# A change to a kernel

A Trainium2 kernel in raw Bass. Each change is traced through the code before it is run; then its result is given, and at the end why.

## The inputs

From the reference program:

~~~python
D_MODEL = 1024
BATCH = 1
SEQ = 256
DEPTH = 1
HEAD_DIM = 64
RWKV_HEADS = 6
RWKV_W = RWKV_HEADS * HEAD_DIM
D_DECAY_LORA = 64
D_AAA_LORA = 64
D_GATE_LORA = 128
RWKV_SPLITS = (RWKV_W, RWKV_W, RWKV_W, D_DECAY_LORA, D_AAA_LORA, D_GATE_LORA)
RWKV_COLS = sum(RWKV_SPLITS)
GN_EPS = 64e-5
NSA_Q_HEADS = 6
NSA_KV_GROUPS = 2
NSA_Q_PER_KV = NSA_Q_HEADS // NSA_KV_GROUPS
NSA_W = NSA_Q_HEADS * HEAD_DIM
NSA_KV_W = NSA_KV_GROUPS * HEAD_DIM
NSA_N_BRANCH = 3
NSA_SPLITS = (NSA_W,) + (NSA_KV_W,) * 6 + (NSA_Q_HEADS * NSA_N_BRANCH,)
NSA_COLS = sum(NSA_SPLITS)
CMP_LEN = 32
CMP_STRIDE = 16
CMP_HIDDEN = 128
SEL_LEN = 64
SEL_TOPK = 16
WINDOW = 512
Q_BLOCK = 64
FORCED_BONUS = 1e3
NEG_INF = -1e30
S5_GROUPS = 16
S5_CH = 16
S5_W = S5_GROUPS * S5_CH
S5_STATE = 64
DT_MIN = 0.001
DT_MAX = 0.1
D_MIX = RWKV_W + NSA_W + S5_W
N_IN = RWKV_COLS + NSA_COLS + S5_W
D_FF = 2816
CONV_W = 3
PLE_DIM = 256
NORM_EPS = 1e-6
DEPTH_2 = 2
N_POOL_LAYERS = DEPTH_2 // 2
ATTN_BLOCK = 128
def setup_inputs(seed=0):
    out = dict(first_inputs(seed))
    for name, value in second_inputs(seed + 1).items():
        if name != "x":
            out[name + "_2"] = value
    return out
def setup_inputs(seed=0):
    import zlib
    import numpy as np
    out = dict(_drawn_inputs(seed))
    spreads = {}
    factors = {'post_mix_norm': 3.738,
     'pre_ffn_norm': 3.498,
     'post_ffn_norm': 4.765,
     'rw_k_k': 7.73,
     'rw_k_a': 4.228,
     'rw_gn_w': 4.828,
     'rw_gn_b': 4.522,
     'cmp_pe_k': 64.0,
     'cmp_pe_v': 8.0,
     's5_lam_re': 64.0,
     's5_lam_im': 25.6,
     's5_log_dt': 26.544,
     's5_b_re': 36.896,
     's5_b_im': 35.752,
     's5_c_re': 36.808,
     's5_c_im': 36.28,
     'conv_b': 3.578,
     'ple_norm': 8.0,
     'ada_b_2': 3.27,
     'norm1_g_2': 7.089,
     'norm2_g_2': 4.892,
     'pool_scale_2': 3.654,
     'kv_norm_g_2': 8.0,
     'kv_ada_b_2': 8.0,
     'ffn_conv_b_2': 8.0}
    for name, (base, spread) in spreads.items():
        noise = np.random.default_rng([zlib.crc32(name.encode()), seed]).standard_normal(out[name].shape)
        drawn = base * np.exp(spread * noise) if base else spread * noise
        out[name] = __import__('jax').numpy.asarray(drawn.astype(out[name].dtype))
    for name, factor in factors.items():
        out[name] = (out[name] * factor).astype(out[name].dtype)
    return out
~~~

## The kernel

This version passes the check below. Parts that the changes do not touch are left out, as marked.

~~~python
import itertools
import math
from contextlib import ExitStack
import concourse.bass as bass
from concourse import mybir
F32 = mybir.dt.float32
F32R = mybir.dt.float32r
ALU = mybir.AluOpType
ACT = mybir.ActivationFunctionType
AX = mybir.AxisListType
P = 128
T = 256
D = 1024
KT = D // P
FF = 2816
FT = FF // P
HD = 64
BANKS = 8
SLOTS = 6
SLOT = 2048
# ... lines 21 to 50 left out
    def settle(self):
        for signal, value in self.open.values():
            self.eng.wait_ge(signal, value)
        self.open = {}
def two_block_kernel(nc, a, out):
    ctx = ExitStack()
    with ctx:
        sems = {}
        def sem(name):
            if name not in sems:
                sems[name] = ctx.enter_context(nc.semaphore(name))
            return sems[name]
# ... lines 63 to 82 left out
        sums = late[:, 0:512]
        cond_pad = shaped(late[:, 512:1016], KT, 63)
        row_pick = late[:, 2788:2816]
        cdist = shaped(sb("cdist", 30), 2, NCMP)
        cbias = shaped(sb("cbias", 180), 2, 6, NCMP)
        block3 = sb("block3", 3)
        block2 = sb("block2", 2)
        row_ok = sb("row_ok", 2)
        par = sb("par", 6 * P + 8)
        dt_rows = sb("dt_rows", 2)
        dt_wide = sb("dt_wide", P)
        drv = sb("drv", 32)
        cond = sb("cond", KT)
        first_gain = sb("first_gain", KT)
        gain_rows = sb("gain_rows", P, KT)
        mod = sb("mod", 112)
        gsc = sb("gsc", 40)
        pT = shaped(sb("pT", 2 * T), 2, T)
        h = shaped(sb("h", KT * T), KT, T)
        rs = sb("rs", 16)
        gn_small = shaped(sb("gn_small", 24), 2, 3, 2, 2)
        HN, ARENA0, ARENA = SLOTS * SLOT, SLOTS * SLOT + 2 * KT * T, 27520
        def place(name, off, dtype, *dims):
            with ExitStack() as brief:
                if off:
                    brief.enter_context(nc.sbuf_tensor(name + "_offset", [P, off], F32))
                flat = brief.enter_context(nc.sbuf_tensor(name, [P, math.prod(dims)], dtype))
            return shaped(flat, *dims)
        ring = place("ring", 0, F32, SLOTS, SLOT)
        ring_lo = place("ring_lo", 0, F32R, SLOTS, SLOT)
        hn = place("hn", HN, F32, KT, T)
        hn_lo = place("hn_lo", HN, F32R, KT, T)
        hn_hi = place("hn_hi", HN + KT * T, F32R, KT, T)
        hn_pair = place("hn_pair", HN, F32R, KT, 2, T)
        up_lo, up_hi = hn_pair[:, :, 0, :], hn_pair[:, :, 1, :]
        h_last = place("h_last", HN + KT * T, F32, KT, T)
        arena = place("arena", ARENA0, F32, 1, ARENA)[:, 0, :]
        def at(off, *dims):
            n = math.prod(dims)
            assert off + n <= ARENA, (off, dims)
            flat = arena[:, off:off + n]
            return flat if len(dims) == 1 else shaped(flat, *dims)
        def parts(name, off, *dims):
            assert off + math.prod(dims) <= ARENA
            return place(name, ARENA0 + off, F32R, *dims)
        banks = ctx.enter_context(nc.psum_tensor("banks", [P, BANKS, 512], F32))
        xtok = at(0, 2, D)
        stage = at(2048, 6, P)
        ptok = at(2816, 2, T)
        zs = at(0, RW_TILES, T)
        kcs = at(2816, 4, T)
        kd = at(3840, 4, T)
        qT = at(4864, 3, T)
        vtok = at(5632, 2, T)
        gate = at(6144, 2, 18)
        uT = at(6208, 2, T)
        lora_w = at(6720, 384)
        g2_w = at(7104, 384)
        cw2 = at(7488, 3, HD)
        M0 = 7680
        tabC, tabS = at(M0, 8, T), at(M0 + 2048, 8, T)
        BT = at(M0 + 4096, 2, 2, P)
        CT = at(M0 + 4608, 2, 2, P)
        wglu = at(M0 + 5120, 2, 512)
# ... lines 147 to 172 left out
        TM = [[at(M0 + 768 * i, 2, 3, P) for i in range(6)] + [at(M0 + 15360 + 768 * i, 2, 3, P) for i in range(3)],
              [at(o, 2, 3, P) for o in (2816, 3584, 4352, 5664, 6432, M0 + 17664, M0 + 18432)] +
              [place("hn_a", HN, F32, 2, 3, P), place("hn_b", HN + KT * T, F32, 2, 3, P)]]
# ... lines 176 to 178 left out
        AM = [at(M0 + 10752, 3, 2, P), place("am_1", HN + KT * T, F32, 3, 2, P)]
# ... lines 180 to 186 left out
        act = at(0, FT, T)
        act_pair = parts("act_pair", 6656, FT, 2, T)
        act_parts = [(parts("act_lo", 0, FT, T), parts("act_hi", 13312, FT, T))] + \
# ... lines 190 to 193 left out
        assert 13312 + FT * T <= HI0
        ct = at(5632, 2, 2, T)
# ... lines 196 to 213 left out
        wide_sb = at(12800, T)
# ... lines 215 to 266 left out
        def kmaj(w, c0, c1, k0=0, k1=KT):
            return w.rearrange("(k p) n -> p k n", p=P)[:, k0:k1, c0:c1]
# ... lines 269 to 309 left out
        for f in range(3):
            for i in range(11):
                for x, nm in enumerate(("ug", "uu")):
                    chunk_src[nm, f, i] = k256(ffn_up[f], 11 * x + i)
                    split.add((nm, f, i))
            for m in range(4):
                for i in range(3):
                    chunk_src["down", f, m, i] = k256(ffn_down[f], m, 8 * i, min(8 * i + 8, FT))
# ... lines 318 to 351 left out
        def given_back(job):
# ... lines 353 to 362 left out
            if job[0] == "ug" and job[1] == 0:
                return sem("act_split"), job[2] + 1
            if job[0] == "uu" and job[1] > 0:
                return sem("act_split"), FT * job[1] + job[2] + 1
# ... lines 367 to 373 left out
        def half_no(x, f, j):
            return 2 * (FT - 2) * (f - 1) + 4 * (j // 2 - 1) + 2 * x + j % 2 + 1
# ... lines 376 to 392 left out
        conv_base = [0, 2 * FT, 3 * FT]
# ... lines 394 to 404 left out
        def _(pe):
# ... lines 406 to 447 left out
            def chunk(key):
                if key not in begun:
# ... lines 450 to 453 left out
                    elif key in early:
                        pe.wait_ge(sem("early_lo"), early.index(key))
                    elif key in split:
# ... lines 457 to 468 left out
            def mm(o, l, r, start=True, stop=True, **k):
                return nc.tensor.matmul(o, l, r, start=start, stop=stop, **k)
            def close(ins, jobs=1):
                ins.then_inc(psum_ready, jobs)
            def turn(job, pieces):
                b, off = opened(job), 0
                for src in pieces:
                    n, m = src.shape[0], src.shape[1]
                    last = nc.tensor.transpose(b[0:m, off:off + n], src, ident[0:n, 0:n])
                    off += n
                close(last)
            def tile(job, key, c0, rhs, part=0, kts=KT, m=P, first=None, n=T):
                b = opened(job)
                w = chunk(key)[part]
                for k in range(kts):
                    if first:
                        first(k)
                    l = w[:, k, c0:c0 + m]
                    last = mm(b[0:m, 0:n], l, rhs[:, k, :], start=(k == 0), stop=(k == kts - 1))
                close(last)
            def three_passes(o, w, x, start, stop):
                (w_lo, w_hi), (x_lo, x_hi) = w, x
                mm(o, w_hi, x_hi, start=start, stop=False)
                mm(o, w_hi, x_lo, start=False, stop=False)
                return mm(o, w_lo, x_hi, start=False, stop=stop)
            def two_passes(b, ks, pair, high, start, stop, ready=None):
                for n, ((_, w_hi), k) in enumerate(ks):
                    if ready is not None:
                        ready(k)
                    mm(b, w_hi, pair(k), start=(start and n == 0), stop=False, skip_group_check=True)
                for n, ((w_lo, _), k) in enumerate(ks):
                    last = mm(b[:, T:2 * T], w_lo, high(k), start=False, stop=(stop and n == len(ks) - 1),
                              skip_group_check=True)
                return last
            def paired_tile(job, key, c0):
                b = opened(job)
                w = chunk(key)
                last = two_passes(b, [([v[:, k, c0:c0 + P] for v in w], k) for k in range(KT)],
                                  lambda k: hn_pair[:, k, :, :], lambda k: up_hi[:, k, :], True, True)
                close(last)
            def split_tile(job, key, c0, x, m=P):
                b = opened(job)
                w = chunk(key)
                for k in range(KT):
                    last = three_passes(b[0:m, 0:T], [v[:, k, c0:c0 + m] for v in w], [v[:, k, :] for v in x],
                                        k == 0, k == KT - 1)
                close(last)
            def split_rows(job, outs, key, x):
                b = opened(job)
                w = chunk(key)
                for cols_, cut in outs:
                    for k in range(KT):
                        last = three_passes(b[:, cols_], [v[:, k, cut] for v in x], [v[:, k, :] for v in w],
                                            k == 0, k == KT - 1)
                close(last)
            def steadied(o, n):
                for _ in range(n):
                    mm(o[:, 0:T], steady[:, :], steady[:, :].unsqueeze(1).broadcast_to([P, 2, P]))
            def first_tiles(rnd, jobs, x, ks=tuple(range(KT)), ms=None, norm=None, idle=0):
                low, high = x
                todo = []
                if norm is not None:
                    b_ms = opened(("ms", norm[0]))
                for job, key, c0 in jobs:
                    b = opened(job)[:, 0:T]
                    todo.append((b, [v[:, :, c0:c0 + P] for v in chunk(key)]))
                steadied(todo[0][0], idle)
                for n, k in enumerate(ks):
                    pe.wait_ge(sem("x_high"), KT * (rnd + 1) + n + 1)
                    for b, (w_lo, w_hi) in todo:
# ... lines 539 to 550 left out
            def mean_square_of(i, b, sq, ks):
                for k in ks:
                    if i == 2:
                        pe.wait_ge(sem("squares_summed"), 1)
                    elif i in SUMMED and k == 0:
                        copied(("acc", i))
                    elif i in SUMMED:
                        pe.wait_ge(sem("squares"), square_base[i] + k + 1)
                    elif k % 2 == 0 or k == KT - 1:
# ... lines 560 to 649 left out
            xz = (hn_lo, hn_hi)
            zt = [(("rw", i) if i < 11 else ("q", i - 11), ("in", i // 2), 128 * (i % 2)) for i in range(14)]
            todo = []
            for job, key, c0 in zt[:2]:
                b = opened(job)[:, 0:T]
                todo.append((b, [v[:, :, c0:c0 + P] for v in chunk(key)]))
            for k in range(KT):
                pe.wait_ge(sem("x_high"), k + 1)
                for b, (_, w_hi) in todo:
                    mm(b, w_hi[:, k, :], hn_hi[:, k, :], start=(k == 0), stop=False)
            for k in range(KT):
                pe.wait_ge(sem("x_split"), k + 1)
                for b, (_, w_hi) in todo:
                    mm(b, w_hi[:, k, :], hn_lo[:, k, :], start=False, stop=False)
            pe.wait_ge(sem("first_lo"), 1)
            for b, (w_lo, _) in todo:
                for k in range(KT):
                    last = mm(b, w_lo[:, k, :], hn_hi[:, k, :], start=False, stop=(k == KT - 1))
# ... lines 668 to 776 left out
            def compressed_values():
                for s in range(2):
                    pe.wait_ge(sem("cmp_probs"), s + 1)
                    turn(("ct", s), [csc[:, s, 3 * g:3 * g + 3, :].rearrange("p a b -> p (a b)") for g in range(2)])
                copied(("vc",))
                for s in range(2):
                    copied(("ct", s))
# ... lines 784 to 796 left out
            for j in range(8):
# ... lines 798 to 801 left out
                elif j == 1:
                    copied(("cmq",))
                    turn(("cmph",), [chid])
                elif j == 2:
                    compressed_keys()
                elif j == 3:
# ... lines 808 to 811 left out
                elif j >= 5:
# ... lines 813 to 818 left out
            for i in range(3, 12):
# ... lines 820 to 830 left out
                elif i == 7:
# ... lines 832 to 838 left out
                elif i == 8:
# ... lines 840 to 843 left out
                elif i == 10:
# ... lines 845 to 901 left out
            def blocks(s):
# ... lines 903 to 905 left out
                heads = [(opened(("H", s, r)), q) for r, q in quarters]
                for c in range(3):
                    for b, q in heads:
                        mm(b[:, c * P:c * P + P], tok4[s][q, 1, c, :], AU[s][q, c, 1, :], stop=False)
                    for b, q in heads:
                        last = mm(b[:, c * P:c * P + P], tok4[s][q, 2, c, :], tok4[s][q, 3, c, :], start=False)
                close(last, len(heads))
# ... lines 913 to 963 left out
            for name, lw, rw, _add, _dst in INV:
# ... lines 965 to 967 left out
                elif name == "Ya":
                    tokens_out(0, (2, 3))
                elif name == "Yb":
                    gram("MT", 0)
                elif name in ("T8", "T16"):
# ... lines 973 to 1029 left out
                    numbered(("xs", i, x), kept[x])
                numbered(("wd", i), kept[3])
                pe.wait_ge(sem("rs_small"), NORM_ORDER.index(i) + 1)
                for s in range(2):
                    last = mm(banks[:, kept[3], s * P:s * P + P], rs_of(i)[:, 2 + s:3 + s].broadcast_to([P, P]), ident[:, :])
                close(last, 4)
                return kept
            projection(0, "out", "out", (hn_lo, hn_hi), (1, sqb), (3, 4, 5, 6, 7, 0, 1, 2))
            ple(2)
            kept = spread_kept(1)
            down_used = [0]
            def last_turn(s, k):
                pe.wait_ge(sem("h_gained"), k + 1)
                o = P * (k % 4)
                return nc.tensor.transpose(last_banks[s, k // 4][:, o:o + P], h_last[:, k, s * P:s * P + P], ident[:, :])
            last_banks = {}
            def ffn(f, first, ms):
                act_lo, act_hi = act_parts[f]
                tiles = [((nm, f, 2 * i + x), (nm, f, i), 128 * x) for i in range(FT // 2) for nm in ("ug", "uu")
                         for x in range(2)]
                begin = 4 if f else 3
                first_tiles(first, tiles[:begin], (up_lo, up_hi) if f else (hn_lo, hn_hi), norm=None if f else (2, sqb), idle=8 if f else 0)
                if f == 0:
                    for bank in kept:
                        held.remove(bank)
                    turn_of[0] = kept[0]
                    spread(2, False)
                    ada_columns()
                for t in tiles[begin:]:
                    if f:
                        paired_tile(*t)
                    else:
                        split_tile(*t, (hn_lo, hn_hi))
                for m in range(4):
                    if f == 0 and m == 2:
                        b = opened(("ms", 4))
                        pe.wait_ge(sem("eb_sum"), 1)
                        for s in range(2):
                            last = mm(b[:, s:s + 1], hn[:, 0, s * P:s * P + P], ones_mean[:, 0:1], start=(s == 0),
                                      skip_group_check=True)
                        close(last)
                    if f == 0 and m == 3:
                        spread(4, False)
                    if m == 0:
                        gathered(ms[0])
                    outs = [opened(("down", f, 2 * m + i)) for i in range(2)]
                    if m == 3:
                        current_job = current[0]
                        b_ms = opened(("ms", ms[0]))
                        current[0] = current_job
                    for c in range(3):
                        key = ("down", f, m, c)
                        w = chunk(key)
                        n = chunk_src[key][0].shape[1]
                        for i in range(2):
                            def act_ready(t):
                                if m == 0 and i == 0:
                                    pe.wait_ge(sem("act_split"), FT * f + t + 1)
                            cut = slice(i * P, i * P + P)
                            if f and 2 * m + i < 7:
                                last = two_passes(outs[i], [([v[:, k, cut] for v in w], 8 * c + k) for k in range(n)],
                                                  lambda t: act_pair[:, t, :, :], lambda t: act_hi[:, t, :], c == 0, c == 2,
                                                  act_ready)
                            else:
                                for k in range(n):
                                    t = 8 * c + k
                                    act_ready(t)
                                    last = three_passes(outs[i][:, 0:T], [v[:, k, cut] for v in w],
                                                        (act_lo[:, t, :], act_hi[:, t, :]), t == 0, t == FT - 1)
# ... lines 1099 to 1128 left out
            projection(2, "pg", "pleg", (hn_lo, hn_hi), (5, sqb), idle=13)
# ... lines 1130 to 1151 left out
            first_tiles(3, tiles[:4], (hn_lo, hn_hi), idle=9)
            split_tile(*tiles[4], (hn_lo, hn_hi))
            pe.wait_ge(sem("bands_ready"), 1)
            grouped(0)
            split_tile(*tiles[5], (hn_lo, hn_hi))
            grouped(1)
            pooled(0)
            split_tile(*tiles[6], (hn_lo, hn_hi))
            pooled(1)
            grouped(2)
            split_tile(*tiles[7], (hn_lo, hn_hi))
# ... lines 1163 to 1167 left out
            def keys(c, br, i):
                key, off = (("kv", 4 * br), 128 * i) if c == 0 else (("kv", 4 * br + c, i), 0)
                split_tile(("dk", c, br, i), key, off, (hn_lo, hn_hi))
# ... lines 1171 to 1173 left out
            def values(c, s):
                b = opened(("dv", c, 0, s))
                w = chunk(("kv", 12 + c))
                for k in range(KT):
                    last = three_passes(b[:, 0:T], [v[:, k, s * P:s * P + P] for v in (hn_lo, hn_hi)],
                                        [v[:, k, :] for v in w], k == 0, k == KT - 1)
                close(last)
            def wide_values(c):
                wide = []
                for x in range(2):
                    key = ("kvw", c, x)
                    for s in range(2):
# ... lines 1186 to 1188 left out
                        for k in range(4):
                            last = three_passes(banks[:, wide[s], :],
                                                [v[:, 4 * x + k, s * P:s * P + P] for v in (hn_lo, hn_hi)],
# ... lines 1192 to 1198 left out
                            used_at[key] = len(job_no)
                        chunk_used[key] = (psum_ready, used_at[key] + 1)
                        yield
            def projections(c):
                for br in range(3):
                    yield keys(c, br, 0)
                for br in range(3):
                    yield queries(c, br, 0)
                yield from wide_values(c)
                for s in range(2):
                    yield values(c, s)
                for br in range(3):
                    yield keys(c, br, 1)
                for br in range(3):
                    yield queries(c, br, 1)
            def dil_scores(i):
                hp, s = i // 2, i % 2
                c, y, nk = hp // 2, hp % 2, P * (s + 1)
                if s == 0:
                    for br in range(3):
                        copied(("dk", c, br, y))
                        copied(("dq", c, br, y))
                heads = [opened(("da", i, x)) for x in range(2)]
                for x, b in enumerate(heads):
                    q = slice(64 * x, 64 * x + 64)
                    keys = dk[q, c % 2, y, :] if s else shaped(dk[q, c % 2, y, :], 4, HD)[:, :, 0:32]
                    mm(b[:, 0:nk], dq[q, c % 2, y, s * P:s * P + P], keys)
                for br in (1, 2):
                    for r in range(4):
                        for x, b in enumerate(heads):
                            q, o = slice(64 * x, 64 * x + 64), nk + HD * (br - 1)
                            last = mm(b[32 * r:32 * r + 32, o:o + HD],
                                      dq[q, c % 2, 2 * br + y, s * P + 32 * r:s * P + 32 * r + 32],
                                      dk[q, c % 2, 2 * br + y, HD * r:HD * r + HD], tile_position=(64 * x, 32 * r))
                close(last, 2)
            def dil_turn(i):
                s = i % 2
                for x in range(2):
                    pe.wait_ge(sem("dil_probs"), 2 * i + x + 1)
                    b = opened(("dp", i, x, 0))
                    for k in range(s + 2):
                        last = nc.tensor.transpose(b[:, k * P:k * P + P], dsc[s][:, x, k * P:k * P + P], ident[:, :])
                    close(last)
            def dil_values(i):
                hp, s = i // 2, i % 2
                c = hp // 2
                for x in range(2):
                    copied(("dp", i, x, 0))
                if i % 4 == 0:
                    for br in (0, 1):
                        for x in range(2):
                            copied(("dv", c, br, x))
                b = opened(("dy", i))
                for kt in range(s + 1):
                    for x in range(2):
                        col_ = HD * (2 * (hp % 2) + x)
                        near = dv_near[:, c % 2, kt, :] if s else dv_first[:, c % 2, :]
                        last = mm(b[64 * x:64 * x + 64, 0:P], near[:, col_:col_ + HD], dpt[s][x][:, kt, :],
                                  start=(kt == 0), stop=False, skip_group_check=True)
                for r in range(4):
                    for x in range(2):
                        col_ = HD * (2 * (hp % 2) + x)
                        last = mm(b[64 * x:64 * x + 64, 32 * r:32 * r + 32], dv_far[:, c % 2, r, col_:col_ + HD],
# ... lines 1262 to 1268 left out
            first_tiles(6, [(("dk", 0, br, i), ("kv", 4 * br), 128 * i) for br in range(2) for i in range(2)],
                        (hn_lo, hn_hi), idle=8)
# ... lines 1271 to 1282 left out
            def out_passes(m, bank, ks):
                w = chunk(("do", m // 2))
                cut = slice(128 * (m % 2), 128 * (m % 2) + 128)
                for k in ks:
                    last = three_passes(banks[:, bank, 0:T], [v[:, k, cut] for v in w], (hn_lo[:, k, :], hn_hi[:, k, :]),
# ... lines 1288 to 1322 left out
            split_tile(("dw", 6), ("do", 3), 0, (hn_lo, hn_hi))
            last_tile(("dw", 7), ("do", 3), (hn_lo, hn_hi), (8, hn2))
            ffn(2, 9, (9, hn))
        def taker(eng):
            def take(job):
                eng.wait_ge(psum_ready, job_no[job] + 1)
                return bank_of(job)
# ... lines 1330 to 1379 left out
        def _(pool):
# ... lines 1381 to 1502 left out
            def attention_low(ks):
                for k in ks:
                    pool.wait_ge(sem("x_high"), KT * 9 + k + 1)
                    led.emit(g.tensor_tensor(hn_lo[:, k, :], attn[:, k, :], hn_hi[:, k, :].bitcast(F32), ALU.subtract),
                             sem("x_split"))
            order = sorted(split_no, key=split_no.get)
            first_up = split_no["ug", 0, 1] + 1
# ... lines 1510 to 1517 left out
            for n, (l, sc, gn) in enumerate(((0, 1, cols("norm1", 8)), (0, 4, cols("norm2", 8)), (2, 1, cols("kv_norm", 8)),
                                             (1, 1, cols("norm1", 8, 8)))):
                c0 = 48 * l + 8 * sc
                led.emit(g.tensor_scalar(gsc[:, 8 * n:8 * n + 8], mod[:, c0:c0 + 8], 1.0, None, ALU.add))
# ... lines 1522 to 1541 left out
        def _(dve):
# ... lines 1543 to 1563 left out
            def take(job):
                modulation_before(job)
                return take0(job)
# ... lines 1567 to 1569 left out
            def tt(o, x, y, op, signal=None, value=None):
                led.emit(v.tensor_tensor(o, x, y, op), signal, value)
# ... lines 1572 to 1644 left out
            scaled_parts(0, lambda k: first_gain[:, k:k + 1], -1, hn_hi, hn_lo, sem("x_scaled"),
# ... lines 1646 to 1808 left out
            def turned_probs():
                for s in range(2):
                    b = take(("ct", s))
                    copy(cpt[s][0:96, :, :], shaped(b[0:96, 0:T], 2, P), *freed(("ct", s)))
            s5_in(0)
            for j in range(8):
# ... lines 1815 to 1828 left out
                elif j == 4:
# ... lines 1830 to 1842 left out
                elif j > 4:
# ... lines 1844 to 1849 left out
            for i in range(3, 12):
# ... lines 1851 to 1861 left out
                elif i == 6:
# ... lines 1863 to 1876 left out
                elif i == 7:
# ... lines 1878 to 1885 left out
                elif i == 8:
# ... lines 1887 to 1891 left out
                elif i == 9:
# ... lines 1893 to 1907 left out
                elif i == 10:
# ... lines 1909 to 1952 left out
            for k in range(3, 8):
                low_part(k - 3, hn_lo[:, k, :], hn[:, k, :], hn_hi[:, k, :])
# ... lines 1955 to 2016 left out
            for c in range(3):
                low_part(5 + c, hn_lo[:, c, :], gw[c], hn_hi[:, c, :])
# ... lines 2019 to 2037 left out
            def ffn(f):
                act_lo, act_hi = act_parts[f]
                W0, B0, n = (row0["conv_w"], row0["conv_b"], 44) if f == 0 else \
                    (row0["fconv_w"] + 66 * (f - 1), row0["fconv_b"] + 22 * (f - 1), 22)
                def in_psum(j):
                    return bank_of(("ug", f, j))[:, T:2 * T] if f == 0 else bank_of(("uu", f, j))[:, 0:T]
                def joined(x, j):
                    b = take((("ug", "uu")[x], f, j))
                    dve.wait_ge(sem("half_copied"), half_no(x, f, j))
                    tt(b[:, 0:T], b[:, T:2 * T], ct[:, j % 2, 1, :], ADD, sem("half_joined"))
                def product(j):
                    u = j % 2
                    if f and j > 1:
                        joined(1, j)
                        settle()
                    dve.wait_ge(sem("gate_act"), FT * f + j + 1)
                    if f:
                        take(("uu", f, j))
                    else:
                        placed(("uu", f, j))
                    other, y = ct[:, u, 1 if f == 0 else 0, :], in_psum(j)
                    tt(act_hi[:, j, :], other, y, MUL)
                    tt(y, other, y, MUL, sem("act_ready"))
                def act_low(j):
                    dve.wait_ge(sem("act_ready"), FT * f + j + 1)
                    tt(act_lo[:, j, :], in_psum(j), act_hi[:, j, :].bitcast(F32), SUB, sem("act_split"))
                def convolved(x, j, between=None):
                    nm = ("ug", "uu")[x]
                    b = take((nm, f, j))
                    if f and j > 1:
                        joined(x, j)
                    if f == 0:
                        tt(b[:, 0:T], b[:, 0:T], wide_sb, MUL, sem("normed"))
                        if between is not None:
                            act_low(between)
                    dve.wait_ge(sem("conv_own"), conv_base[f] + (4 * (j // 2) + 2 * x + j % 2 if f == 0 else j) + 1)
                    t = ct[:, j % 2, x, :]
                    w = W0 + 22 * x + j
                    stt(t[:, 1:T], b[:, 0:T - 1], par[:, w + n:w + n + 1], t[:, 1:T], MUL, ADD)
                    first_tap = led.count["dve_own"]
                    if f and between is not None:
                        act_low(between)
                    dve.wait_ge(sem("dve_own"), first_tap)
                    stt(t[:, 2:T], b[:, 0:T - 2], par[:, w:w + 1], t[:, 2:T], MUL, ADD,
                        *((sem("conv_done"),) if f == 0 and x == 0 else freed((nm, f, j))))
                if f == 0:
                    dve.wait_ge(*freed(("wd", 2)))
                for j in range(0, FT, 2):
                    convolved(0, j, j - 1 if j else None)
                    convolved(0, j + 1)
                    if f == 0:
                        convolved(1, j)
                    product(j)
                    if f == 0:
                        convolved(1, j + 1, j)
                    else:
                        act_low(j)
                    product(j + 1)
                    if f == j == 0:
                        modulation_before(("uu", 0, 2))
                act_low(FT - 1)
                if f:
                    for m in range(8):
                        b = take(("down", f, m))
                        if m < 7:
# ... lines 2103 to 2111 left out
            add_normed_split(1, "post_mix", yb, 1, hn_hi, hn_lo, "pre_ffn")
# ... lines 2113 to 2154 left out
            add_normed_split(3, "post_ffn", yb, 2, hn_hi, hn_lo)
# ... lines 2156 to 2171 left out
            modulated(5, 0, 3, hn_lo, hn_hi, 0)
# ... lines 2173 to 2194 left out
            modulated(6, 1, 5, up_lo, up_hi, 24)
            ffn(1)
            settle()
            wide, _ = modulated(7, 2, 6, hn_lo, hn_hi, 96, residues=True)
# ... lines 2199 to 2239 left out
            for m in (6, 7):
                low_part(64 + m, hn_lo[:, m, :], attn[:, m, :], hn_hi[:, m, :])
# ... lines 2242 to 2247 left out
            modulated(8, 4, 9, up_lo, up_hi, 72)
# ... lines 2249 to 2258 left out
        def _(act_):
# ... lines 2260 to 2263 left out
            def af(o, x, func=ACT.Identity, signal=None, value=None, **k):
                led.emit(nc.scalar.activation(o, x, func, **k), signal, value)
            def sums_before(job):
                while sum_jobs and job_no[sum_jobs[0]] < job_no[job]:
                    aj = sum_jobs.pop(0)
                    af(late_sums if aj[1] else sums, take0(aj), ACT.Identity, *freed(aj))
# ... lines 2270 to 2272 left out
            def reach(job, limit=99):
                sums_before(job)
                while high_done[0] < len(split_order) and limit:
# ... lines 2276 to 2292 left out
                    af(high, raw, ACT.Identity, sem("hi_ready"))
                    high_done[0] += 1
            def take(job):
                reach(job)
                return take0(job)
# ... lines 2298 to 2300 left out
            def high_part(x_hi, x, **k):
                af(x_hi, x, ACT.Identity, sem("x_high"), **k)
# ... lines 2303 to 2330 left out
            af(h[:, 6:8, :], shaped(b, 2, T), ACT.Identity, *freed(("xT", 3)))
            def early_high(c):
# ... lines 2333 to 2336 left out
                af(high, raw, ACT.Identity, sem("early_hi"))
            early_high(0)
            high_parts(0, 0, hn_hi)
# ... lines 2340 to 2350 left out
            def rw(i):
                b = take(("rw", i))
                af(zs[:, i, :], b[:, 0:T], ACT.Identity, sem("shift_own"), scale=omm(i))
            def q_(i):
                b = take(("q", i))
                af(qT[:, i, :], b[:, 0:T], ACT.Identity, *freed(("q", i)), scale=0.125)
            def vtok_(s):
                b = take(("vtok", s))
                af(vtok[:, s, :], b[:, 0:T], ACT.Identity, *freed(("vtok", s)))
            def kc_(i):
                b = take(("kc", i))
                for g in range(2):
                    group = b[64 * g:64 * g + 64, :]
                    af(kcs[0:64, 2 * i + g, :], group[:, 0:T])
                    af(kcs[64:128, 2 * i + g, 0:T - 1], group[:, 1:T], ACT.Identity,
                       *(freed(("kc", i)) if g else (None, None)))
            def kd_(i):
                b = take(("kd", i))
                for g in range(2):
                    for x in range(2):
                        af(kd[64 * x:64 * x + 64, 2 * i + g, :], b[64 * g:64 * g + 64, 0:T], ACT.Identity,
                           *(freed(("kd", i)) if g == x == 1 else (None, None)))
            def u_(i):
                b = take(("u", i))
                af(uT[:, i, :], b[:, 0:T], ACT.Identity, *freed(("u", i)))
# ... lines 2376 to 2392 left out
            for i in range(4):
                q = slice(32 * i, 32 * i + NCMP)
                af(chid[q, :], b[q, 0:P], ACT.Identity, *(freed(("cmq",)) if i == 3 else (None, None)))
# ... lines 2396 to 2400 left out
            af(kcT[:, :, :], shaped(b[:, 0:30], 2, NCMP), ACT.Identity, *freed(("kcT",)))
# ... lines 2402 to 2413 left out
            def nsa_copy(i):
# ... lines 2415 to 2418 left out
                af(npt[:, u].rearrange("p (a b) c -> p a b c", a=2)[:, :, 0:s + 1, :],
                   shaped(b, 2, 2, P)[:, :, 0:s + 1, :], ACT.Identity, *freed(("np", i)))
            nsa_exp(0)
            for i in range(12):
# ... lines 2423 to 2431 left out
                elif i == 5:
# ... lines 2433 to 2435 left out
                elif i == 6:
# ... lines 2437 to 2439 left out
                elif i == 7:
# ... lines 2441 to 2443 left out
                    for c in range(3):
                        b = take(("gp", c))
                        af(W[10][:, c, :], b[:, 0:T], ACT.Identity, *freed(("gp", c)))
# ... lines 2447 to 2451 left out
                elif i == 8:
# ... lines 2453 to 2455 left out
            for c in range(3):
                b = take(("oT", c))
                high_part(hn_hi[:, 3 + c, :], b[:, 0:T])
                af(hn[:, 3 + c, :], b[:, 0:T], ACT.Identity, *freed(("oT", c)))
            for m in range(2):
                gone(("glu", m))
                high_part(hn_hi[:, 6 + m, :], hn[:, 6 + m, :])
            for s in range(2):
                for p in range(2):
                    act_.wait_ge(sem("tri_first"), 2 * s + p + 1)
                    b = take(("L", s, p))
                    af(TM[s][3][:, p], shaped(b[:, 0:384], 3, P), ACT.Identity, *freed(("L", s, p)))
            def tokens_out(s, xs):
                for x in xs:
                    b = take(("tk", s, x))
                    o = AM[s][:, :, 0, :] if x == 0 else tok4[s][:, x]
                    af(o, shaped(b[:, 0:384], 3, P), ACT.Identity, *freed(("tk", s, x)))
            for name, _l, _r, add, dst_ in INV:
                if add is None:
                    for s in range(2):
                        b = take((name, s, 1))
                        af(tmat(s, dst_)[:, 1], shaped(b[:, 0:384], 3, P), ACT.Identity, *freed((name, s, 1)))
                if name in ("Y1", "Ya"):
                    tokens_out(0, (0, 1) if name == "Y1" else (2, 3))
            def solved(s):
                b = take(("au", s, 1))
                af(AU[s][:, :, :, HD:P], shaped(b[:, 0:384], 3, 2, HD), ACT.Identity, *freed(("au", s, 1)))
            def outputs(s):
                b = take(("ol", s))
                af(zs[:, 0:3, s * P:s * P + P], shaped(b[:, 0:384], 3, P), ACT.Identity, *freed(("ol", s)))
# ... lines 2486 to 2491 left out
            def ple(m):
                b = take0(("pl", m))
                af(eb[:, m, :], b[:, 0:T], ACT.Identity, *freed(("pl", m)))
            for c in range(3):
                af(zs[:, 3 + c, :], take0(("gm", c))[:, 0:T], ACT.Square, sem("gn_sq"))
            for c in range(3):
                af(zs[:, c, :], bank_of(("gm", c))[:, 0:T], ACT.Identity, *freed(("gm", c)))
            sqrt_table()
            b = take0(("gv",))
            af(gn_small[:, 0].rearrange("p a b c -> p (a b c)"), b[:, 0:12], ACT.Sqrt, *freed(("gv",)), bias=gn_eps_col)
            for m in (0, 1, 4, 5, 6, 7):
                ple(m)
            reach(("gw", 2), 1)
            for c in range(3):
                act_.wait_ge(sem("mix_rw"), c + 1)
                high_part(hn_hi[:, c, :], bank_of(("gw", c))[:, 0:T])
            def out_squares(i, jobs, y, k0=0):
                sqrt_table()
                for k, job in enumerate(jobs, k0):
                    b = take(job) if k < 7 else take0(job)
                    o = sqb[:, k, :] if k else take0(("acc", i))[:, 0:T]
                    af(o, b[:, 0:T], ACT.Square, sem("squares"))
                    af(y[:, k, :], b[:, 0:T], ACT.Identity, *freed(job))
            def modulate(i, n, high, sh, slots=None):
                high_parts(i, n, high, lambda k: mod[:, sh + k:sh + k + 1], slots)
            def ffn(f):
                act_lo, act_hi = act_parts[f]
                W0, B0, n = (row0["conv_w"], row0["conv_b"], 44) if f == 0 else \
                    (row0["fconv_w"] + 66 * (f - 1), row0["fconv_b"] + 22 * (f - 1), 22)
                def own(x, j):
                    if f == 0:
                        if j or x:
                            reach((("ug", "uu")[x], f, j))
                        act_.wait_ge(sem("normed"), 4 * (j // 2) + 2 * x + j % 2 + 1)
                        b = bank_of((("ug", "uu")[x], f, j))
                    else:
                        b = take(("ug", f, j))
                        if j > 1:
                            act_.wait_ge(sem("half_joined"), half_no(x, f, j))
                    if j >= 2:
                        act_.wait_ge(sem("act_ready" if x or f else "gate_act"), FT * f + j - 1)
                    w, bc = W0 + 2 * n + 22 * x + j, B0 + 22 * x + j
                    af(ct[:, j % 2, x, :], b[:, 0:T], ACT.Identity, sem("conv_own"), scale=par[:, w:w + 1],
                       bias=par[:, bc:bc + 1])
                def gated(j):
                    if f or j:
                        reach(("uu", f, j))
                    t = ct[:, j % 2, 0, :]
                    if f == 0:
                        act_.wait_ge(sem("conv_done"), j + 1)
                        af(bank_of(("ug", f, j))[:, T:2 * T], t, ACT.Gelu_apprx_tanh, sem("gate_act"))
                    else:
                        act_.wait_ge(*freed(("ug", f, j)))
                        af(t, t, ACT.Silu, sem("gate_act"))
                def half_copy(x, j):
                    b = take((("ug", "uu")[x], f, j))
                    if x == 0 and j > 3:
                        act_.wait_ge(sem("half_joined"), half_no(1, f, j - 2))
                    af(ct[:, j % 2, 1, :], b[:, 0:T], ACT.Identity, sem("half_copied"))
                for j in range(0, FT, 2):
                    paired = f and j
                    if paired:
                        half_copy(0, j)
                    own(0, j)
                    if paired:
                        half_copy(0, j + 1)
                        gated(j)
                    own(0, j + 1)
                    if paired:
                        half_copy(1, j)
                    else:
                        gated(j)
                    if f == 0:
                        own(1, j)
                    gated(j + 1)
                    if paired:
                        half_copy(1, j + 1)
                    if f == 0:
                        own(1, j + 1)
            out_squares(1, [("out", m) for m in range(8)], yb)
            root(1)
            ple(2)
            x = norm_slots(1)
            for k in range(KT):
                if k == 0:
                    ple(3)
                act_.wait_ge(sem("h_ready"), k + 1)
                high_part(hn_hi[:, k, :], x[k % 3], scale=col("pre_ffn", k))
                af(sqb[:, k, :], x[k % 3], ACT.Square, sem("squares"))
                af(h[:, k, :], x[k % 3], ACT.Identity, sem("h_copied"))
            reach(("ms", 2), 1)
            root(2)
            settle()
            af(drv[:, 21:22], eps_col, ACT.Gelu_apprx_tanh)
            af(wide_sb, take0(("wd", 2))[:, 0:T], ACT.Identity, *freed(("wd", 2)))
            ffn(0)
            act_.wait_ge(psum_ready, job_no["uu", 0, FT - 1] + 1)
            for k in range(0, KT, 2):
                af(hn[:, k:k + 2, :], eb[:, k:k + 2, :], ACT.Square, sem("eb_squares"))
            out_squares(3, [("down", 0, m) for m in range(4)], yb)
            root(4)
            out_squares(3, [("down", 0, m) for m in range(4, 8)], yb, 4)
            root(3)
            x = norm_slots(3)
            for k in range(KT):
                act_.wait_ge(sem("h_ready"), 8 + k + 1)
                high_part(hn_hi[:, k, :], x[k % 3])
                af(h[:, k, :], x[k % 3], ACT.Identity, sem("h_copied"))
            def gate_square(k):
                act_.wait_ge(sem("h_ready"), 2 * KT + k + 1)
# ... lines 2602 to 2612 left out
            modulate(5, 1, hn_hi, 0)
            def pool_in(m):
                b = take(("pi", m))
                af(pu[:, m, :], b[:, 0:T], ACT.Identity, *freed(("pi", m)))
            def grouped(gq):
                b = take(("pv", gq, 0))
                af(pv[:, 0, gq * T:gq * T + T], b[:, 0:T], ACT.Identity, *freed(("pv", gq, 0)))
            def pooled(m):
                b = take(("pp", m))
                high_part(eT_hi[:, m, :], b[:, 0:T], scale=col("pool_scale", m))
                af(b[:, T:2 * T], b[:, 0:T], ACT.Identity, sem("pp_scaled"), scale=col("pool_scale", m))
# ... lines 2624 to 2642 left out
            modulate(6, 2, up_hi, 24)
# ... lines 2644 to 2646 left out
            modulate(7, 3, hn_hi, 96)
            reach(("dk", 0, 0, 0))
            modulate(7, 4, hn2_hi, 48, second_slots)
            def keys_out(c, br, i):
                b = take(("dk", c, br, i))
                af(dk[:, c % 2, 2 * br + i, :], b[:, 0:T], ACT.Identity, *freed(("dk", c, br, i)))
            def values_out(c, s):
# ... lines 2654 to 2656 left out
                af(dv_near[:, c % 2, s, :], b[:, 0:T], ACT.Identity, *freed(("dv", c, 0, s)))
            def wide_values_out(c):
                for s in range(-2, 2):
                    if s >= 0:
                        b = take(("dv", c, 1, s))
                        for br in range(2):
                            for r in range(2):
                                af(dv_far[64 * br:64 * br + 64, c % 2, 2 * s + r, :],
                                   b[64 * r:64 * r + 64, T * br:T * br + T], ACT.Identity,
                                   *(freed(("dv", c, 1, s)) if br == r == 1 else (None, None)))
                    yield
            def queries_out(c, br, i):
                b = take0(("dq", c, br, i)) if (c, i) == (3, 1) else take(("dq", c, br, i))
                af(shaped(dq[:, c % 2, 2 * br + i, :], 2, 4, 32), query_order(b[:, 0:T], 2), ACT.Identity, *freed(("dq", c, br, i)), scale=0.125)
# ... lines 2671 to 2700 left out
            def attention_high(ks):
                for k in ks:
                    for s in range(2):
                        act_.wait_ge(*freed(("dy", 2 * k + s)))
                    high_part(hn_hi[:, k, :], attn[:, k, :])
# ... lines 2706 to 2708 left out
            for i in range(16):
                if i >= 2:
                    act_.wait_ge(psum_ready, job_no["dy", i - 2] + 1)
                for x in range(2):
                    b = take(("dp", i, x, 0)) if 0 < i < 12 else take0(("dp", i, x, 0))
                    n = 2 + i % 2
                    af(dpt[i % 2][x][:, 0:n, :], shaped(b[:, 0:n * P], n, P), ACT.Identity, *freed(("dp", i, x, 0)))
# ... lines 2716 to 2729 left out
            modulate(8, 5, up_hi, 72)
            ffn(2)
            sqrt_table()
            for k in range(KT):
# ... lines 2734 to 2736 left out
                af(h_last[:, k, :], h[:, k, :], ACT.Identity, sem("h_gained"), scale=col("final", k))
            root(9)
            act_.wait_ge(sem("rs_small"), NORM_ORDER.index(9) + 1)
            for x in range(2):
                b = take0(("fin", 1, x))
                af(outt[:, 1, 512 * x:512 * x + 512], b, ACT.Identity, *freed(("fin", 1, x)), scale=rs_of(9)[:, 3:4])
# ... lines 2743 to 2764 left out
~~~

## The check

Each version is built for the chip and then run in the instruction-level simulator with its race detector on. The run must end, and the outputs must be finite and agree with the reference within bounds. A version can fail by a data race, a semaphore race, a deadlock, NaN or inf, wrong values, a read of memory that it has not written, or a refusal by the build. The simulator fills memory that was never written with NaN and refuses most reads of bytes that still belong to an earlier tile.

## Change 1, to the kernel above

~~~diff
--- before.py
+++ after.py
@@ -1227,7 +1227,7 @@
                     for r in range(4):
                         for x, b in enumerate(heads):
                             q, o = slice(64 * x, 64 * x + 64), nk + HD * (br - 1)
-                            last = mm(b[32 * r:32 * r + 32, o:o + HD],
+                            last = mm(heads[0][32 * r:32 * r + 32, o:o + HD],
                                       dq[q, c % 2, 2 * br + y, s * P + 32 * r:s * P + 32 * r + 32],
                                       dk[q, c % 2, 2 * br + y, HD * r:HD * r + HD], tile_position=(64 * x, 32 * r))
                 close(last, 2)
~~~

### Trace

1. The single hunk is in `dil_scores(i)`, inside the loop over `br in (1, 2)`, `r in range(4)` and `x, b in enumerate(heads)`. The matmul destination changes from `b[32 * r:32 * r + 32, o:o + HD]` to `heads[0][32 * r:32 * r + 32, o:o + HD]`. It touches the PSUM banks of jobs `("da", i, 0)` and `("da", i, 1)`. Operands, `tile_position=(64 * x, 32 * r)` and `close(last, 2)` are unchanged.

2. Shapes for i=0: hp=0, s=0, c=0, y=0, nk=128. For br=1, `o = 128 + 64*0 = 128`, so columns 128..191; for br=2, 192..255. For i=1 (s=1, nk=256) the columns are 256..319 and 320..383. For i=15: hp=7, s=1, c=3, y=1, nk=256, the same columns. The width of 512 is never exceeded, and the output start partition 32r agrees with the column tile 32r. The operands are the same as before, so legality of shape is unchanged.

3. Writes by hand for i=0, br=1, r=0. x=0: q=0..63, output `heads[0][0:32, 128:192]`, row tile 0. x=1: q=64..127, output `heads[0][0:32, 128:192]`, row tile 64. Both go through `mm`, whose defaults are `start=True, stop=True`. The Trainium skill's PSUM page states that a first matmul clears the written bits and overwrites its output elements, so if the two run in order the second head's far scores replace the first head's in bank 0.

4. What remains in bank 1: only the near scores, `mm(b[:, 0:nk], ...)`, columns 0..127 for i=0. Columns 128..255 of `heads[1]` are not written by this job. They hold whatever the bank's previous job left, or nothing if no job ever wrote there. With many jobs before this one, rotating over eight 512-column banks, earlier wide jobs such as `("dv", c, 1, s)` or down tiles at `b[:, T:2*T]` have written the columns, so NaN from untouched memory is improbable.

5. Who reads bank 1's far columns? The softmax readers of `("da", i, x)` lie in omitted lines. The printed `dil_turn` transposes `dsc[s][:, x, k*P:k*P+P]` for k in range(s+2), that is 256 columns for s=0 and 384 for s=1, for each x. So both heads' probabilities cover nk+128 columns, and `dil_values` multiplies `dv_far` by them. Bank 1's stale far columns therefore take part in head 1, and head 0 uses head 1's far scores. Finite wrong values follow if nothing stops the run earlier.

6. Does a bank conflict come first? The question is whether two TensorE writes from different row tiles into one bank and quadrant overlap. x=0 uses row tile 0 and x=1 row tile 64, a 64-row tiling, alternating with no wait between them. In the passing code, x picks the bank: row tile 0 writes `heads[0]`, row tile 64 writes `heads[1]`. The change puts both into `heads[0]`, in the same quadrant 32r and the same columns.

7. The Trainium skill's PSUM page says different row tiles cannot access the same bank at the same time, that software must synchronise them, and that two such writes into one bank and quadrant raise a collision. The TensorE page says matmuls on distinct row groups run concurrently, with starts about 4 ns apart. Nothing orders the pair: no `wait_ge` or semaphore stands between x=0 and x=1. Issue order alone does not keep the accesses apart.

8. Is the same pattern present in passing code? `dil_values` writes `b[64 * x:64 * x + 64, 0:P]` with both x into one bank, from `dpt[s][x][:, kt, :]` over 128 rows; there x selects disjoint columns of the array and partitions, not different row tiles. `blocks(s)` writes each quarter's `heads` bank with its own q. So printed row-tiled pairs keep one bank per row tile, as `heads` does here, which fits a rule the check enforces.

9. Semaphores: `close(last, 2)` still increments `psum_ready` by two, `last` is still the final matmul (br=2, r=3, x=1), and matmuls complete in program order. No count moves, so a deadlock is excluded.

10. Weighing: wrong values are certain from steps 3 to 5 if execution reaches the end. The unsynchronised same-bank writes from different row tiles occur at the first `dil_scores(0)`, before any output is compared, and a race detector with PSUM bank conflicts in its scope meets them first. Whether the simulator's detector models row-tile conflicts is not shown; if it does not, the run finishes with finite wrong values. The forecast is a data race, with wrong values as the nearest alternative.

Verdict before the run: it fails with a data race (chance of passing: 2 in 100).

### Result

The version failed with a data race.

~~~text
PsumBankConflict: PSUM bank conflict (core 0): PE WRITE(banks) and the earlier PE WRITE(banks) both use PSUM bank 2, partitions 0-31, and nothing orders them: the earlier instruction is PE instruction #5508 and engine PE is only synchronized with PE instructions through #5481. PSUM collision: two Tensor Engine matmuls from different row tiles (stationary operands at SBUF partitions 0 and 64, tiling mode 64x32) write the same PSUM bank quadrant (partitions 0-31 and 0-31) without ordering. The PE array runs different row tiles of one tiling mode concurrently; on trn2 this is NRT error 1004 (PSUM_COLLISION) at 4 or more fp32 columns per matmul and silently wrong sums at 1-2 columns.
Prior Instruction I-6568 :  PE Matmult out=[dt.float32@banks_set+1152:[[4096, 32], [1, 64]]] in=[dt.float32@arena_set+512:[[27520, 64], [1, 64]], dt.float32@arena_set+6656:[[27520, 64], [1, 32]]] start_tensor_calc=True stop_tensor_calc=True tile_size=(64, 32) tile_position=(0, 0) 
Current Instruction I-6569 :  PE Matmult out=[dt.float32@banks_set+1152:[[4096, 32], [1, 64]]] in=[dt.float32@arena_set+1761792:[[27520, 64], [1, 64]], dt.float32@arena_set+1767936:[[27520, 64], [1, 32]]] start_tensor_calc=True stop_tensor_calc=True tile_size=(64, 32) tile_position=(64, 0) 
~~~

## Why change 1 failed

Another version passed the same check. Against the failing version (the hunks that bear on the fault; 7 others are left out):

~~~diff
--- before.py
+++ after.py
@@ -1227,7 +1229,7 @@
                     for r in range(4):
                         for x, b in enumerate(heads):
                             q, o = slice(64 * x, 64 * x + 64), nk + HD * (br - 1)
-                            last = mm(heads[0][32 * r:32 * r + 32, o:o + HD],
+                            last = mm(b[32 * r:32 * r + 32, o:o + HD],
                                       dq[q, c % 2, 2 * br + y, s * P + 32 * r:s * P + 32 * r + 32],
                                       dk[q, c % 2, 2 * br + y, HD * r:HD * r + HD], tile_position=(64 * x, 32 * r))
                 close(last, 2)
~~~

In `dil_scores`, the changed `last = mm(heads[0][32 * r:32 * r + 32, o:o + HD],` sends both trips of `for x, b in enumerate(heads)` to one bank. `x` still selects `q = slice(64 * x, 64 * x + 64)` and `tile_position=(64 * x, 32 * r)`, so consecutive matmuls come from row tiles 0 and 64.

The message names I-6568 and I-6569, both writing `banks_set+1152`. With 512 columns a bank, 1152 is bank 2, column 128. That is `o = nk + HD * (br - 1)` with nk = 128 and br = 1, and partitions 0-31 mean r = 0. The pair is likely from `dil_scores(0)`. The second stationary operand, 1767936, is 64 × 27520 + 6656: partition 64 at the first's offset. No wait separates the two, and PE was synchronized only through #5481 while the earlier write is #5508.

The repair's `last = mm(b[32 * r:32 * r + 32, o:o + HD],` gives each row tile its own bank again, as the near-score matmuls do. That cures the fault and also returns head 1's scores to its own bank. The rule is in the Trainium skill's PSUM page and in the message: different row tiles of one tiling mode must not write one bank and quadrant unordered. Both give error 1004 at 4 or more fp32 columns; these write 64, so a chip would be harmed too (not run).

The trace in hindsight. The forecast was right. Steps 6 and 7 decided it: one destination bank, row tiles 0 and 64, no wait between. Step 3's "bank 0" is false as a bank number: the message shows bank 2; the trace used the index within `heads`, and step 4's "bank 1" carries the same labelling. The columns 128..191 and the quadrant 0-31 are confirmed. Step 4's "NaN from untouched memory is improbable" rested on guessed earlier bank contents, and step 5's softmax reader is left out. Its example `b[:, T:2*T]` is also off: with T = 256 that slice is columns 256..511, which does not reach columns 128..255. Step 10's doubt whether the detector models row-tile conflicts is settled: it does. The second fault, head 1's far scores in the wrong bank, was not run to an output; the passing version lacks it because it writes to `b`.

To carry over. When a change redirects the destination of row-tiled matmuls, compare the stationary operands' start partitions with the bank and quadrant of each output: writes from different row tiles of one tiling mode need separate banks or quadrants, or an ordering between them.
